# A change to a kernel

A Trainium2 kernel in raw Bass. Each change is traced through the code before it is run; then its result is given, and at the end why.

## The inputs

From the reference program:

~~~python
D_MODEL = 1024
BATCH = 1
SEQ = 512
DEPTH = 2
GRID_W = 64
CTX_LEN = 256
EPS = 1e-6
ROPE_THETA = 10000.0
Q_BLOCK = 128
MIX_HALF = D_MODEL // 2
HEAD_DIM = 64
GQA_Q_HEADS = MIX_HALF // HEAD_DIM
GQA_KV_HEADS = GQA_Q_HEADS // 4
GQA_IN = (GQA_Q_HEADS + 2 * GQA_KV_HEADS) * HEAD_DIM
HG_DK = 128
HG_DV = 128
HG_HEADS = MIX_HALF // HG_DV
HG_W = HG_HEADS * HG_DK
HG_IN = 5 * HG_W
GLA_CHUNK = 64
MLA_HEADS = MIX_HALF // HEAD_DIM
MLA_NOPE = 64
MLA_ROPE = 32
MLA_V = 64
MLA_Q_RANK = 384
MLA_KV_RANK = 256
MLA_IN = MLA_Q_RANK + MLA_KV_RANK + MLA_ROPE
S5_WIDTH = MIX_HALF
S5_GROUP = 16
S5_GROUPS = S5_WIDTH // S5_GROUP
S5_STATE = 64
EVEN_IN = GQA_IN + HG_IN
ODD_IN = MLA_IN + S5_WIDTH
MIX_OUT = 2 * MIX_HALF
PEER_HEADS = 8
PEER_KEYS = 128
N_EXPERTS = PEER_KEYS * PEER_KEYS
PEER_TOPK = 16
PEER_QDIM = 256
PEER_HALF = PEER_QDIM // 2
PEER_BLOCK = 128
N_EVEN = (DEPTH + 1) // 2
N_ODD = DEPTH // 2
kernel_name = 'hybrid_gqa_hgrn2_mla_s5_peer_dit'
~~~

The reference program's inputs, by name, type and shape:

~~~text
x: float32 [1, 512, 1024]
c: float32 [1, 1024]
ctx: float32 [1, 256, 1024]
c_ctx: float32 [1024]
ada_w: float32 [2, 1024, 6144]
ada_b: float32 [2, 6144]
norm1_g: float32 [2, 1024]
norm2_g: float32 [2, 1024]
ev_w_in: float32 [1, 1024, 3328]
ev_w_out: float32 [1, 1024, 1024]
gqa_qn_g: float32 [1, 64]
gqa_kn_g: float32 [1, 64]
hg_lb_logits: float32 [2, 2, 512]
hg_onorm_g: float32 [1, 128]
od_w_in: float32 [1, 1024, 1184]
od_w_out: float32 [1, 1024, 1024]
mla_qa_g: float32 [1, 384]
mla_w_qup: float32 [1, 384, 768]
mla_kva_g: float32 [1, 256]
mla_w_kvup: float32 [1, 256, 1024]
s5_a_re: float32 [1, 2, 32, 64]
s5_a_im: float32 [1, 2, 32, 64]
s5_log_dt: float32 [1, 2, 32]
s5_b_re: float32 [1, 2, 32, 64, 16]
s5_b_im: float32 [1, 2, 32, 64, 16]
s5_c_re: float32 [1, 2, 32, 16, 64]
s5_c_im: float32 [1, 2, 32, 16, 64]
s5_d: float32 [1, 512]
s5_w_glu: float32 [1, 512, 512]
s5_b_glu: float32 [1, 512]
peer_wq: float32 [2, 1024, 2048]
peer_keys: float32 [2, 8, 2, 128, 128]
peer_u: float32 [2, 16384, 1024]
peer_v: float32 [2, 16384, 1024]
final_g: float32 [1024]
~~~

## The kernel

This version passes the check below. Parts that the changes do not touch are left out, as marked.

~~~python
from contextlib import ExitStack
import numpy as np
import concourse.bass as bass
from concourse import mybir
F32 = mybir.dt.float32
F32R = mybir.dt.float32r
U32 = mybir.dt.uint32
ACT = mybir.ActivationFunctionType
ALU = mybir.AluOpType
AX = mybir.AxisListType
P = 128
D = 1024
DK = D // P
CTX, LAT = 256, 512
T = CTX + LAT
GRID_W = 64
EPS = 1e-6
BANK = 512
GQA_Q, GQA_KV, HEAD = 8, 2, 64
GQA_IN = (GQA_Q + 2 * GQA_KV) * HEAD
HG_HEADS = 4
EVEN_IN = GQA_IN + 5 * 512
MLA_H, MLA_NOPE, MLA_ROPE, MLA_V = 8, 64, 32, 64
# ... lines 24 to 29 left out
SLOTS = PEER_H * TOPK
# ... lines 31 to 43 left out
        self.engine, self.sem, self.n = engine, sem, 0
# ... lines 45 to 47 left out
    def settle(self):
        self.engine.wait_ge(self.sem, self.n)
# ... lines 50 to 56 left out
        Arena.uses[name] = n = Arena.uses.get(name, 0) + 1
        return name if n == 1 else f"{name}_{n}"
    def sb(self, name, shape, dt=F32):
        return self.stack.enter_context(self.nc.sbuf_tensor(Arena.fresh(name), shape, dt))
# ... lines 61 to 78 left out
    def __init__(self, a, g, units, ring, sums, turned, width=BANK, rows=None):
        self.g, self.units, self.ring, self.sums, self.at = g, units, ring, sums, turned
# ... lines 81 to 121 left out
        own = Steps(dve, self.scaled)
# ... lines 123 to 152 left out
        block = a.block()
        ps = g.ps
        @block.sync
        def _(sp):
            sp.dma_start(g.ident[:], g.d["k_ident"]).then_inc(const_loaded, 16)
            for j in range(T // P):
                src = g.d["ctx"][0, j * P:(j + 1) * P, :] if j < 2 else g.d["x"][0, (j - 2) * P:(j - 1) * P, :]
                sp.dma_start(tokens[:, j, :], src).then_inc(tile_loaded[j], 16)
# ... lines 161 to 236 left out
def stage_norm(nc, g, layer, which, t0, hi, lo, room, w_view, blocks, latents_first=False, later=None):
# ... lines 238 to 246 left out
    with ExitStack() as stack:
# ... lines 248 to 256 left out
        spent = sq[:, 2:4].rearrange("p k t -> p (k t)")
        mod = later and ModPiece(a, g, *later, 3 * BANK, 4 * BANK,
                                 rows=spent[:, 0:2 * BANK].rearrange("p (r c) -> p r c", r=2))
        block = a.block()
        ps = g.ps
# ... lines 262 to 264 left out
        def _(sp):
            for j in range(mod.n if mod else 0):
                mod.load(sp, j)
            for b, (c0, cols, _) in enumerate(blocks[:W_RING]):
                sp.dma_start(weight_slots(room)[:, b, :, 0:cols], w_view[:, :, c0:c0 + cols]).then_inc(w_loaded, 16)
            sp.wait_ge(w_loaded, 16 * W_RING)
        @block.scalar
        def _(act):
# ... lines 273 to 276 left out
            for k in range(DK):
                for i, (s, b, e) in enumerate(streams):
                    act.wait_ge(scaled, len(streams) * k + i + 1)
                    nc.scalar.activation(hi[:, k, cols(b, e)], x_n[:, k % 2, cols(b, e)], ACT.Identity,
                                         bias=g.mod[:, layer, shift + k, s:s + 1]).then_inc(hi_ready, 1)
# ... lines 282 to 302 left out
        def _(dve):
# ... lines 304 to 321 left out
            def scale(k):
# ... lines 323 to 349 left out
def stage_project_split(nc, g, name, h_hi, h_lo, w_view, blocks, room, kc=DK):
    RING, SLOTS_PS = W_RING, 4
    widest = max(cols for _, cols, _ in blocks)
    units = [(b, kind, place, out) for b, (_, _, us) in enumerate(blocks) for kind, place, out in us]
    with ExitStack() as stack:
# ... lines 355 to 361 left out
        block = a.block()
        ps = g.ps
        @block.sync
        def _(sp):
            for b, (c0, cols, _) in enumerate(blocks):
                if b >= RING:
                    sp.wait_ge(lo_ready, b - RING + 1)
                    sp.dma_start(w_raw[:, b % RING, :, 0:cols], w_view[:, :, c0:c0 + cols])\
                        .then_inc(w_loaded[b % RING], 16)
# ... lines 371 to 409 left out
        ends = {max(u for u in range(len(units)) if units[u][0] == b): b for b in range(len(blocks))}
# ... lines 411 to 413 left out
        def _(dve):
            def lo(b):
                dve.wait_ge(hi_ready, b + 1)
                nc.vector.tensor_tensor(of_block(w_lo, b), of_block(w_raw, b), of_block(w_hi, b).bitcast(F32),
                                        ALU.subtract).then_inc(lo_ready, 1)
# ... lines 419 to 427 left out
        def _(act):
            def hi(b):
# ... lines 430 to 432 left out
                nc.scalar.copy(of_block(w_hi, b), of_block(w_raw, b)).then_inc(hi_ready, 1)
            for b in range(min(RING, len(blocks))):
                hi(b)
            for u in range(len(units)):
                if u % 2:
                    act.wait_ge(summed, u + 1)
                    nc.scalar.copy(units[u][3], result(u)).then_inc(kept_s, 1)
# ... lines 440 to 448 left out
def stage_gqa_heads(nc, g, proj, q_t, k_t, spare, later):
    NT, NH, N = T // P, GQA_Q + GQA_KV, (GQA_Q + GQA_KV) * HEAD
    with ExitStack() as stack:
# ... lines 452 to 461 left out
        block = a.block()
        ps = g.ps
        @block.sync
        def _(sp):
            sp.dma_start(gain[:, 0, :], g.d["gqa_qn_g"].to_broadcast([P, HEAD])).then_inc(loaded, 16)
            sp.dma_start(gain[:, 1, :], g.d["gqa_kn_g"].to_broadcast([P, HEAD])).then_inc(loaded, 16)
            sp.dma_start(rope[:], g.d["k_rope_gqa"]).then_inc(loaded, 16)
            for j in range(mod.n):
                mod.load(sp, j)
        @block.vector
        def _(dve):
# ... lines 473 to 499 left out
            dve.sem_inc(ready, 2)
            for t in range(2, NT):
# ... lines 502 to 517 left out
                dve.sem_inc(ready, 1)
# ... lines 519 to 539 left out
        def _(act):
            act.wait_ge(root_in, 1)
            nc.scalar.activation(rstd[:], rstd[:], ACT.Sqrt).then_inc(rooted, 1)
            for t in range(NT):
# ... lines 544 to 549 left out
                nc.scalar.copy(k_t[:, t * P:(t + 1) * P], ps[:, at + 4 * P:at + 5 * P]).then_inc(kept, 1)
            for j in range(NT // 2, mod.n):
                mod.keep_row(nc, act, j)
def stage_attention(nc, g, units):
    widest = max(u[1].shape[1] for u in units)
    with ExitStack() as stack:
# ... lines 556 to 561 left out
        scores_ready, max_ready, exps_ready, probs_ready, transposed, probs_t_ready, mixed, out_kept, own_v = a.sem(
            "scores_ready", "max_ready", "exps_ready", "probs_ready", "transposed", "probs_t_ready", "mixed",
            "out_kept", "own_v")
        block = a.block()
        ps = g.ps
# ... lines 567 to 575 left out
        def _(pe):
# ... lines 577 to 594 left out
            def mix(p):
                tiles = units[2 * p][1].shape[1] // P
                pe.wait_ge(probs_t_ready, 2 * p + 2)
                if p >= 2:
                    pe.wait_ge(out_kept, p - 1)
# ... lines 600 to 616 left out
        def _(dve):
# ... lines 618 to 632 left out
            def output(p):
                dve.wait_ge(mixed, p + 1)
                nc.vector.tensor_copy(units[2 * p + 1][4], ps[:, output_at(p)]).then_inc(out_kept, 1)
# ... lines 636 to 647 left out
        def _(act):
            def exps(u):
# ... lines 650 to 655 left out
                nc.scalar.activation(probs[:, u % 4, 0:n], scores_at(u, 0, n), ACT.Exp,
                                     bias=neg_max[:, u % 2], accum_out=sums[:, u % 2]).then_inc(exps_ready, 1)
            def keep_turned(u):
# ... lines 659 to 662 left out
                nc.scalar.copy(probs_t[:, u % 4, 0:n], ps[:, TURN:TURN + n]).then_inc(probs_t_ready, 1)
# ... lines 664 to 671 left out
def build(nc, d, out, until=99, keep=None):
# ... lines 673 to 676 left out
    Arena.stages = 0
    g.d, g.out = d, out
    g.keep = keep
    with ExitStack() as stack:
        a = Arena(nc, stack)
        psum = stack.enter_context(nc.psum_tensor("banks", [P, 8 * BANK], F32))
        g.ps = psum
        g.fetched = [nc.alloc_semaphore(f"fetched{r}", num=FETCH_SEM + r) for r in range(RING)]
# ... lines 685 to 690 left out
        g.gs = a.sb("gs", [P, 2, 2, DK, 2])
        g.x_t = a.sb("x_t", [P, DK, T])
        g.cond = a.sb("cond", [P, DK, 2])
        g.pick = g.vec[:, VEC_ROWS:VEC_ROWS + 2]
        stage_load_tokens(nc, g)
        if until >= 1:
# ... lines 697 to 705 stand in the diff
        lb = a.sb("lb", [P, 5, 2, HG_HEADS])
        gate_ready, sig_ready, f_ready, log_ready, lb_in, lb_exp, own_v, cum_done = a.sem(
            "gate_ready", "sig_ready", "f_ready", "log_ready", "lb_in", "lb_exp", "own_v", "cum_done")
        restart, spent = spare[:, 0:2], spare[:, 2:4].rearrange("p k t -> p (k t)")
        mod = ModPiece(a, g, later, [a.sb(f"ada_ring{r}", [P, DK, BANK]) for r in range(2)], 0, BANK,
                       rows=spent[:, 0:2 * BANK].rearrange("p (r c) -> p r c", r=2))
        block = a.block()
        at = VEC["lb"][0]
        logits = g.vec[:, at:at + 16].rearrange("p (d e h) -> p d e h", d=2, e=2)
        @block.sync
        def _(sp):
            for j in range(mod.n):
                mod.load(sp, j)
        @block.tensor
        def _(pe):
            for j in range(mod.n):
                mod.products(nc, pe, j)
                if j:
                    mod.to_channels(nc, pe, j - 1)
            mod.to_channels(nc, pe, mod.n - 1)
        @block.scalar
        def _(act):
# ... lines 728 to 739 stand in the diff
        @block.vector
        def _(dve):
            mod.clear(nc, dve)
            own = Steps(dve, own_v)
            own(nc.vector.tensor_tensor(lb[:, 2], logits[:, :, 0], logits[:, :, 1], ALU.max))
            own.settle()
            for e in range(2):
                nc.vector.tensor_tensor(lb[:, e], logits[:, :, e], lb[:, 2], ALU.subtract).then_inc(lb_in, 1)
# ... lines 748 to 753 left out
            own(nc.vector.tensor_tensor(lb[:, 3], lb[:, 0], lb[:, 1], ALU.add))
            own.settle()
            own(nc.vector.reciprocal(lb[:, 3], lb[:, 3]))
            own.settle()
            own(nc.vector.tensor_tensor(lb[:, 4], lb[:, 0], lb[:, 3], ALU.mult))
            own.settle()
            own(nc.vector.tensor_scalar(lb[:, 3], lb[:, 4], -1.0, 1.0, ALU.mult, ALU.add))
            own.settle()
# ... lines 762 to 776 stand in the diff
                        src, out = src[:, ::-1], out[:, ::-1]
                    last = nc.vector.tensor_tensor_scan(out, restart[:, d][:, ::-1] if d else restart[:, d], src,
                                                        0.0, ALU.mult, ALU.add)
# ... lines 780 to 817 stand in the diff
                if d:
                    sp.wait_ge(pairs_ready, HG_HEADS * NC)
# ... lines 820 to 982 stand in the diff
        sq = a.sb("sq", [P, HG_HEADS, T])
        silu = hg[:, 3]
        NT = T // P
        rstd = a.sb("rstd", [P, HG_HEADS, NT])
        turned = sq[:].rearrange("p h (m t) -> p h m t", t=P)
        squared, summed, root_in, rooted, turn_in, spread, silu_ready, normed, w_loaded, own_v = a.sem(
            "squared", "summed", "root_in", "rooted", "turn_in", "spread", "silu_ready", "normed", "w_loaded",
            "own_v")
        block = a.block()
        ps = g.ps
# ... lines 993 to 995 left out
        def _(sp):
            load_rows(sp, w, w_rows, w_loaded)
            sp.wait_ge(w_loaded, 16 * len(w_rows))
        @block.scalar
        def _(act):
            for h in range(HG_HEADS):
                nc.scalar.activation(sq[:, h], y_t[:, 4 + h], ACT.Square).then_inc(squared, 1)
            act.wait_ge(root_in, 1)
            nc.scalar.activation(rstd[:], rstd[:], ACT.Sqrt).then_inc(rooted, 1)
            nc.scalar.activation(silu, hg[:, 3], ACT.Silu).then_inc(silu_ready, 1)
# ... lines 1006 to 1022 left out
        def _(dve):
# ... lines 1024 to 1032 left out
            for h in range(HG_HEADS):
                nc.vector.tensor_tensor(turned[:, h], g.ident[:].unsqueeze(1).to_broadcast([P, NT, P]),
                                        rstd[:, h].unsqueeze(2).to_broadcast([P, NT, P]), ALU.mult).then_inc(turn_in, 1)
# ... lines 1036 to 1041 left out
        def _(pool):
            pool.wait_ge(silu_ready, 1)
            for h in range(HG_HEADS):
                pool.wait_ge(normed, h + 1)
                nc.gpsimd.tensor_tensor(y_t[:, 4 + h], y_t[:, 4 + h], silu[:, h], ALU.mult)
# ... lines 1047 to 1049 left out
def stage_mix_out(nc, g, layer, y_t, t0, w):
    n = T - t0
    with ExitStack() as stack:
# ... lines 1053 to 1059 left out
        block = a.block()
        ps = g.ps
# ... lines 1062 to 1079 left out
        def _(act):
            def round_w(m):
                if m >= 2:
                    act.wait_ge(summed, m - 1)
                nc.scalar.copy(w_hi[:, m % 2], block_of(m)).then_inc(w_hi_ready, 1)
            round_w(0)
            for k in range(DK):
                nc.scalar.copy(y_hi[:, k], y_t[:, k]).then_inc(y_hi_ready, 1)
            for m in range(1, DK):
                round_w(m)
        @block.vector
        def _(dve):
            def rest_w(m):
                dve.wait_ge(w_hi_ready, m + 1)
                nc.vector.tensor_tensor(w_lo[:, m % 2], block_of(m), w_hi[:, m % 2].bitcast(F32),
                                        ALU.subtract).then_inc(w_lo_ready, 1)
            rest_w(0)
            for k in range(DK):
                dve.wait_ge(y_hi_ready, k + 1)
                nc.vector.tensor_tensor(y_lo[:, k], y_t[:, k], y_hi[:, k].bitcast(F32),
                                        ALU.subtract).then_inc(y_lo_ready, 1)
# ... lines 1101 to 1114 left out
def stage_scores(nc, g, layer, q_t, scores_d, x_d, n):
    NT, G2 = n // P, 2 * PEER_H
    with ExitStack() as stack:
# ... lines 1118 to 1125 left out
        block = a.block()
        ps = g.ps
        @block.sync
        def _(sp):
            sp.dma_start(keys[:], g.d["peer_keys"][layer].rearrange("h s n k -> n (h s) k")).then_inc(loaded, 16)
            sp.dma_start(x_d, g.x_t[:]).then_inc(x_stored, 16)
            for t in range(NT):
                sp.wait_ge(score_ready, t + 1)
                sp.dma_start(scores_d[t], score[:, t % 2]).then_inc(stored[t % 2], 16)
            for b in range(2):
                sp.wait_ge(stored[b], 16 * (NT // 2))
            sp.wait_ge(x_stored, 16)
# ... lines 1138 to 1153 left out
        def _(act):
            act.wait_ge(keys_turned, 1)
            nc.scalar.copy(keys_t[:], ps[:, 0:4 * BANK].rearrange("p (g n) -> p g n", n=P)).then_inc(keys_ready, 1)
            for t in range(NT):
                at = (t % 2) * 4 * BANK
                act.wait_ge(scored, t + 1)
                if t >= 2:
                    act.wait_ge(stored[t % 2], 16 * (t // 2))
                nc.scalar.copy(score[:, t % 2], ps[:, at:at + 4 * BANK].rearrange("p (g n) -> p g n", n=P))\
                    .then_inc(score_ready, 1)
TB, QUAD, HOTS, GROUP = 32, 4, 4, 4
# ... lines 1165 to 1168 left out
class Turns:
    def __init__(self, n, dense):
# ... lines 1171 to 1177 left out
        self.first = 52
        self.step = (self.rows - self.first - 4) / self.quads
        self.end = max(self.rows, self.quad_row(self.quads - 1) + 1)
        steps = [(j * SLOTS, 0, "second", j) for j in range(1, self.fetched)]
        steps += [(self.normal_row(self.order.index(d)), 1, "slots", d) for d in range(dense)]
        steps += [(self.quad_row(q), 2, "quad", q) for q in range(self.quads)]
        self.events, self.at = {}, {}
        for row, _, kind, i in sorted(steps):
# ... lines 1186 to 1197 left out
    def us(self, row):
        steps = min(max(row, 0), (len(self.order) - 1) * 32)
# ... lines 1200 to 1202 left out
def stage_peer_activate(nc, g, layer, hi, lo, scores_d, acts_d, table, plan, expert, weight):
# ... lines 1204 to 1207 left out
    with ExitStack() as stack:
# ... lines 1209 to 1231 left out
        part = a.sb("part", [P, 2, P, TB])
# ... lines 1233 to 1241 left out
        h_ready, turned, ut_ready, acted, gelued, hot_ready, multiplied, kept, first_ready, own_a = a.sem(
# ... lines 1243 to 1249 left out
        block = a.block()
        ps = g.ps
# ... lines 1252 to 1378 left out
        def _(act):
            def turned_out(i, half):
                act.wait_ge(turned, 2 * i + half + 1)
                if i >= 2:
                    act.wait_ge(acted, i - 1)
                c = half * HALF * P
                nc.scalar.copy(u_t[:, i % 2, c:c + BANK], ps[:, TURN + c:TURN + c + BANK]).then_inc(ut_ready, 1)
# ... lines 1386 to 1627 left out
        block = a.block()
        ps = g.ps
        ACC = 4 * BANK
        _, _, col, stream = spans[0]
# ... lines 1632 to 1656 left out
        def _(pool):
            for s in range(plan.rows):
                if s >= V_RING:
                    pool.wait_ge(consumed, s - V_RING + 1)
                t = s // SLOTS
                pool.indirect_dma_start(
                    out=ring[:, s % V_RING, :], out_offset=None, in_=rows_of_v,
                    in_offset=bass.IndirectOffsetOnAxis(ap=expert[:, t, s % SLOTS:s % SLOTS + 1], axis=0))\
                    .then_inc(fetched[s % V_RING], 16)
        @block.scalar
        def _(act):
            for t in range(NG):
                act.wait_ge(consumed, (t + 1) * SLOTS)
                nc.scalar.copy(y_tok[:, t], acc(0)).then_inc(half_kept, 1)
# ... lines 1671 to 1767 left out
def stage_rms_channels(nc, g, x, kc, gain, factor=1.0):
# ... lines 1769 to 1777 left out
        block = a.block()
        ps = g.ps
        SPREAD, SUMS = 0, 2 * BANK
        @block.scalar
        def _(act):
            for k in range(kc):
                nc.scalar.activation(sq[:, k], x[:, k], ACT.Square).then_inc(squared, 1)
            act.wait_ge(root_in, 1)
            nc.scalar.activation(rstd[:], rstd[:], ACT.Sqrt).then_inc(rooted, 1)
# ... lines 1787 to 1833 left out
        k_turned = a.sb("k_turned", [MLA_ROPE, T])
        loaded, product, kept, kept_v, swapped, swap_free, k_ready, own_v = a.sem(
            "loaded", "product", "kept", "kept_v", "swapped", "swap_free", "k_ready", "own_v")
        block = a.block()
        ps = g.ps
        SWAP = 6 * BANK
        units = []
# ... lines 1841 to 1854 left out
        def _(sp):
            sp.dma_start(w_q[:], g.d["mla_w_qup"][0].rearrange("(k p) n -> p k n", p=P)).then_inc(loaded, 16)
            sp.dma_start(w_kv[:], g.d["mla_w_kvup"][0].rearrange("(k p) n -> p k n", p=P)).then_inc(loaded, 16)
            sp.dma_start(rope[:], g.d["k_rope_mla"]).then_inc(loaded, 16)
            sp.dma_start(swap[:], g.d["k_rope_swap"]).then_inc(loaded, 16)
# ... lines 1860 to 1929 left out
def stage_s5(nc, g, u_n, z_t, later):
    N, L = 2 * S5_TILES, S5_L
    with ExitStack() as stack:
# ... lines 1933 to 1937 left out
        steps = a.sb("steps", [P, S5_POWERS + S5_N])
# ... lines 1939 to 1943 left out
        eye = a.sb("eye", [P, S5_C])
# ... lines 1945 to 1982 left out
        block = a.block()
        ps = g.ps
# ... lines 1985 to 2135 left out
        def _(act):
# ... lines 2137 to 2157 left out
            def keep_w(r):
                c, part, four = chunk_of(r)
# ... lines 2160 to 2224 left out
        def _(dve):
# ... lines 2226 to 2255 left out
            def powers():
# ... lines 2257 to 2265 left out
                dve.sem_inc(powers_ready, 1)
            def inputs_held():
# ... lines 2268 to 2295 left out
                dve.sem_inc(powers_ready, 1)
            def held_powers(c):
# ... lines 2298 to 2316 left out
                dve.sem_inc(ba_ready, 1)
            def phases(d):
# ... lines 2319 to 2330 left out
                dve.sem_inc(phase_ready, 1)
            def scan(b):
# ... lines 2333 to 2344 left out
                dve.sem_inc(bu_used, 1)
# ... lines 2346 to 2365 left out
                dve.sem_inc(states_ready, 1)
                if b % 4 == 3:
                    dve.sem_inc(trig_used, 1)
            def keep_kernels():
# ... lines 2370 to 2382 left out
                dve.sem_inc(kernel_kept, 1)
# ... lines 2384 to 2405 left out
def stage_s5_glu(nc, g, z_t, w_out, w_rows):
    with ExitStack() as stack:
# ... lines 2408 to 2411 left out
        block = a.block()
        ps = g.ps
        @block.sync
        def _(sp):
            sp.dma_start(w[:], g.d["s5_w_glu"][0].rearrange("(k p) n -> p k n", p=P)).then_inc(loaded, 16)
            load_rows(sp, w_out, w_rows, w_loaded)
            sp.wait_ge(w_loaded, 16 * len(w_rows))
        @block.tensor
        def _(pe):
            pe.wait_ge(loaded, 16)
            for m in range(4):
                for k in range(4):
                    last = nc.tensor.matmul(ps[:, m * BANK:(m + 1) * BANK], w[:, k, m * P:(m + 1) * P], z_t[:, k],
                                            start=(k == 0), stop=(k == 3))
                last.then_inc(summed, 1)
        @block.scalar
        def _(act):
            for m in range(4):
                act.wait_ge(summed, m + 1)
                at = VEC["s5_bglu"][0] + m
                nc.scalar.activation(gate[:, m], ps[:, m * BANK:(m + 1) * BANK], ACT.Sigmoid,
                                     bias=g.vec[:, at:at + 1]).then_inc(gated, 1)
        @block.vector
        def _(dve):
            dve.wait_ge(summed, 4)
            for m in range(4):
                dve.wait_ge(gated, m + 1)
                nc.vector.tensor_tensor(z_t[:, m], z_t[:, m], gate[:, m], ALU.mult)
def stage_output(nc, g):
    x = g.x_t[:, :, CTX:T]
    at = VEC["final"][0]
# ... lines 2443 to 2447 left out
        block = a.block()
        ps = g.ps
        @block.tensor
        def _(pe):
            for t in range(LAT // P):
                for k in range(DK):
                    last = nc.tensor.transpose(ps[:, t * 1024 + k * P:t * 1024 + (k + 1) * P],
                                               x[:, k, t * P:(t + 1) * P], g.ident[:])
                last.then_inc(turned, 1)
        @block.vector
        def _(dve):
            for t in range(LAT // P):
                dve.wait_ge(turned, t + 1)
                nc.vector.tensor_copy(rows[:, t], ps[:, t * 1024:(t + 1) * 1024]).then_inc(kept, 1)
        @block.sync
        def _(sp):
            for t in range(LAT // P):
                sp.wait_ge(kept, t + 1)
                sp.dma_start(g.out[0, t * P:(t + 1) * P, :], rows[:, t]).then_inc(stored, 16)
            sp.wait_ge(stored, 16 * (LAT // P))
def peer(nc, g, layer, t0, until=99):
    n = T - t0
    spans = [(0, LAT, CTX, 0)] + ([(LAT, T, 0, 1)] if t0 == 0 else [])
    with ExitStack() as stack:
# ... lines 2472 to 2480 left out
        with ExitStack() as inner:
# ... lines 2482 to 2484 left out
            with ExitStack() as scope:
# ... lines 2486 to 2489 left out
                with ExitStack() as early:
# ... lines 2491 to 2493 left out
                    stage_norm(nc, g, layer, 1, t0, hi, lo, room, wq, blocks, latents_first=True,
                               later=None if layer else ([(1, 2), (1, 3)], ring))
# ... lines 2496 to 2501 left out
def layer_even(nc, g, until):
    w_in = g.d["ev_w_in"][0].rearrange("(k p) n -> p k n", p=P)
    with ExitStack() as stack:
        a = Arena(nc, stack)
        y_t = a.sb("y_t", [P, DK, T])
        with ExitStack() as inner:
            b = Arena(nc, inner)
            hg = b.sb("hg", [P, 4, HG_HEADS, T])
            hg_v = b.sb("hg_v", [P, T // P, 512])
            with ExitStack() as scope:
# ... lines 2512 to 2514 left out
                with ExitStack() as early:
# ... lines 2516 to 2518 left out
                    pairs = proj[:, :, 0:512].rearrange("p t (j kv c) -> p t kv j c", j=4, kv=2)
# ... lines 2520 to 2531 left out
                if until >= 2:
                    q_t = c.sb("q_t", [P, 4, T])
                    k_t = c.sb("k_t", [P, T])
                    spare = y_t[:, 0:6].rearrange("p k t -> p (k t)")[:, 0:DK * BANK]
                    stage_gqa_heads(nc, g, proj, q_t, k_t, spare.rearrange("p (k c) -> p k c", k=DK),
                                    [(0, 6), (0, 7), (0, 8), (0, 9)])
                if until >= 3:
                    units = []
                    for t in range(T // P):
                        keys = CTX if t < CTX // P else T
                        for j in range(4):
                            for kv in range(2):
                                rows = slice(64 * kv, 64 * kv + 64)
                                def v(i, kv=kv):
                                    return values[:, i, kv * HEAD:(kv + 1) * HEAD]
                                units.append((q_t[rows, j, t * P:(t + 1) * P], k_t[rows, 0:keys], v, 64 * kv,
                                              y_t[:, j, t * P:(t + 1) * P]))
# ... lines 2549 to 2560 stand in the diff
                rows += [(slice(0, P), k, w_out[k * P:(k + 1) * P, :]) for k in range(4, DK)]
                w = b.sb("w_out", [P, DK, D])
                stage_hgrn2_readout(nc, g, hg, y_t, w, rows)
                if until >= 5:
                    stage_mix_out(nc, g, 0, y_t, 0, w)
    if until >= 6:
        peer(nc, g, 0, 0, until)
def layer_odd(nc, g, until):
    w_in = g.d["od_w_in"][0].rearrange("(k p) n -> p k n", p=P)
    with ExitStack() as stack:
        a = Arena(nc, stack)
        y_t = a.sb("y_t", [P, DK, LAT])
# ... lines 2573 to 2621 left out
def rope_table(rot_dim):
    axis_dim = rot_dim // 2
    inv = np.float32(10000.0) ** (-np.arange(0, axis_dim, 2, dtype=np.float32) / np.float32(axis_dim))
    t = np.arange(LAT)
    angle = np.stack([(t // GRID_W).astype(np.float32)[:, None] * inv,
                      (t % GRID_W).astype(np.float32)[:, None] * inv], 1)
    return np.stack([np.cos(angle), np.sin(angle)]).astype(np.float32)
def constants():
    gqa = rope_table(HEAD).reshape(2, 4, P, 2, 16).transpose(2, 0, 1, 3, 4)
    masks = np.zeros((2, P, NL, P), np.float32)
    key, query = np.arange(P)[:, None], np.arange(P)[None, :]
    for e, m in enumerate(HG_LEVELS):
# ... lines 2634 to 2640 stand in the diff
    sin = sin * np.where(channel // 8 % 2 == 0, -1.0, 1.0).astype(np.float32)[:, None]
    swap = np.zeros((MLA_ROPE, MLA_ROPE), np.float32)
    swap[channel ^ 8, channel] = 1.0
    steps = np.concatenate([np.arange(S5_POWERS), np.arange(S5_N)]).astype(np.float32)
    return {"k_rope_mla": np.ascontiguousarray(np.stack([cos, sin], 1)), "k_rope_swap": swap,
            "k_s5_steps": np.tile(steps, (P, 1)),
            "k_hg_masks": masks.reshape(2, P, NL * P), "k_ident": np.eye(P, dtype=np.float32),
            "k_iota": np.tile(np.arange(P, dtype=np.float32), (P, 1)), "k_rope_gqa": np.ascontiguousarray(gqa)}
# ... lines 2649 to 2660 left out
~~~

## The check

Each version is built for the chip and then run in the instruction-level simulator with its race detector on. The run must end, and the outputs must be finite and agree with the reference within bounds. A version can fail by a data race, a semaphore race, a deadlock, NaN or inf, wrong values, a read of memory that it has not written, or a refusal by the build. The simulator fills memory that was never written with NaN and refuses most reads of bytes that still belong to an earlier tile. The race detector takes semaphore waits and drains, with what follows from them, as order. Queue order serves between TensorE's matmuls and transposes, except in the row-tile case below; on another engine it does not order a compute instruction's write after an earlier compute instruction's read, whatever the distance. It also counts as data races, when nothing orders them, two engines on one PSUM bank and 32-partition quadrant, reads included; two matmuls from different row tiles of one tiling mode into one bank and quadrant; and two Pool instructions in which different Q7 cores both read or both write the same 16 partitions, the cores being counted from each operand's start partition. A wait on an engine's compute instruction covers its earlier compute instructions. Most reads of SBUF or PSUM bytes last written under another tensor's name are refused, padding included.

## Change 1, to the kernel above

~~~diff
--- before.py
+++ after.py
@@ -697,9 +697,9 @@
             layer_even(nc, g, until)
         if until >= 8:
             layer_odd(nc, g, until)
-HG_LEVELS = (64, 32, 16, 8, 4, 2, 1)
+HG_LEVELS = (64, 32, 16, 8, 4, 2)
 NL = len(HG_LEVELS) + 1
-def stage_hgrn2_gates(nc, g, hg, forget, keep_k, cum, spare, later):
+def stage_hgrn2_gates(nc, g, hg, forget, key_cum, cum, spare, later):
     N = HG_HEADS * T
     with ExitStack() as stack:
         a = Arena(nc, stack)
@@ -728,12 +728,14 @@
             act.wait_ge(lb_in, 2)
             nc.scalar.activation(lb[:, 0:2], lb[:, 0:2], ACT.Exp).then_inc(lb_exp, 1)
             for d in range(2):
-                nc.scalar.activation(keep_k[:, d * 4:d * 4 + 4], hg[:, 1 + d], ACT.Sigmoid).then_inc(sig_ready, 1)
+                nc.scalar.activation(key_cum[:, d * 4:d * 4 + 4], hg[:, 1 + d], ACT.Sigmoid).then_inc(sig_ready, 1)
             for d in range(2):
                 act.wait_ge(f_ready, d + 1)
                 if d:
                     act.wait_ge(cum_done, 1)
-                nc.scalar.activation(forget[:], keep_k[:, d * 4:d * 4 + 4], ACT.Ln).then_inc(log_ready, 1)
+                f = key_cum[:, d * 4:d * 4 + 4]
+                nc.scalar.activation(forget[:], f, ACT.Ln).then_inc(log_ready, 1)
+                nc.scalar.activation(f, f, ACT.Ln, bias=1.0, scale=-1.0).then_inc(log_ready, 1)
                 mod.keep_row(nc, act, d)
             for j in range(2, mod.n):
                 mod.keep_row(nc, act, j)
@@ -762,15 +764,13 @@
             for d in range(2):
                 dve.wait_ge(sig_ready, d + 1)
                 for h in range(HG_HEADS):
-                    own(nc.vector.tensor_scalar(keep_k[:, d * 4 + h], keep_k[:, d * 4 + h], lb[:, 3, d, h:h + 1],
+                    own(nc.vector.tensor_scalar(key_cum[:, d * 4 + h], key_cum[:, d * 4 + h], lb[:, 3, d, h:h + 1],
                                                 lb[:, 4, d, h:h + 1], ALU.mult, ALU.add))
                 own.settle()
-                nc.vector.tensor_scalar(keep_k[:, d * 4:d * 4 + 4], keep_k[:, d * 4:d * 4 + 4], 1e-19, None,
-                                        ALU.max).then_inc(f_ready, 1)
+                nc.vector.tensor_scalar(key_cum[:, d * 4:d * 4 + 4], key_cum[:, d * 4:d * 4 + 4], 1e-19, 1.0 - 2.0 ** -24,
+                                        ALU.max, ALU.min).then_inc(f_ready, 1)
             for d in range(2):
-                dve.wait_ge(log_ready, d + 1)
-                own(nc.vector.tensor_scalar(keep_k[:, d * 4:d * 4 + 4], keep_k[:, d * 4:d * 4 + 4], -1.0, 1.0,
-                                            ALU.mult, ALU.add))
+                dve.wait_ge(log_ready, 2 * d + 1)
                 for h in range(HG_HEADS):
                     src, out = forget[:, h], cum[:, d * 4 + h]
                     if d:
@@ -780,38 +780,46 @@
                     if h < HG_HEADS - 1:
                         own(last)
                 last.then_inc(cum_done, 1)
+                dve.wait_ge(cum_done, d + 1)
+                dve.wait_ge(log_ready, 2 * d + 2)
+                own(nc.vector.tensor_tensor(key_cum[:, d * 4:d * 4 + 4], cum[:, d * 4:d * 4 + 4],
+                                            key_cum[:, d * 4:d * 4 + 4], ALU.subtract))
             mod.keep(nc, dve)
-def stage_hgrn2_scan(nc, g, hg, hg_v, keep_k, cum, y_t):
+def stage_hgrn2_scan(nc, g, hg, hg_v, key_cum, cum, y_t):
     NC = T // P
+    LEVELS = len(HG_LEVELS)
     units = [(d, h) for d in range(2) for h in range(HG_HEADS)]
     orders = [list(range(NC)), [1, 0] + list(range(NC - 1, 1, -1))]
+    chunks = [(u, d, h, i, orders[d][i]) for u, (d, h) in enumerate(units) for i in range(NC)]
     with ExitStack() as stack:
         a = Arena(nc, stack)
         masks = a.sb("masks", [P, NL * P])
-        z_even = a.sb("z", [P, len(HG_LEVELS), T])
-        expo = a.sb("expo", [P, 2, T])
-        q_dec_even = a.sb("q_dec", [P, T])
+        z_even = a.sb("z", [P, LEVELS + 2, T])
+        q_decs = a.sb("q_dec", [P, 2, T])
         k_dec = a.sb("k_dec", [P, T])
         k_tok = a.sb("k_tok", [P, T])
         last_decs = a.sb("last_dec", [P, 2, NC])
-        spent = hg[:, 1:3].rearrange("p d h t -> p (d h) t")
-        z_of = (z_even[:], spent[:, 0:len(HG_LEVELS)])
-        q_dec_of = (q_dec_even[:], spent[:, len(HG_LEVELS)])
+        z_of = (z_even[:], hg[:, 1:3].rearrange("p d h t -> p (d h) t"))
         state = a.sb("state", [P, 2, P])
         pairs = a.sb("pairs", [P, 2, NL * P])
-        (mask_loaded, expo_in, expo_out, z_ready, multiplied, k_turned, k_tok_ready, gram_ready, pairs_ready,
+        (mask_loaded, expo_in, expo_out, z_ready, k_dec_ready, k_turned, k_tok_ready, gram_ready, pairs_ready,
          out_ready, out_kept, update_ready, state_ready, own_v) = a.sem(
-            "mask_loaded", "expo_in", "expo_out", "z_ready", "multiplied", "k_turned", "k_tok_ready", "gram_ready",
+            "mask_loaded", "expo_in", "expo_out", "z_ready", "k_dec_ready", "k_turned", "k_tok_ready", "gram_ready",
             "pairs_ready", "out_ready", "out_kept", "update_ready", "state_ready", "own_v")
         block = a.block()
         ps = g.ps
-        E = len(HG_LEVELS) + 2
         GRAM, TURN, OUT, UPD = 0, 4 * BANK, 6 * BANK, 7 * BANK
+        BASE, QDEC, STEPS = LEVELS, LEVELS + 1, LEVELS + 2
+        shares = [range(0, 2), range(2, 4), range(4, 6), range(6, 7), range(7, 8), range(0)]
+        def gram_at(n):
+            return GRAM + n % 2 * 2 * BANK
         def sides(m, x, d):
             v = x.rearrange("p (b i t) -> p b i t", i=2, t=m)
             r = v[:, :, 0, m - 1:m] if d == 0 else v[:, :, 1, 0:1]
             return v[:, :, 1 - d, :], v[:, :, d, :], r.to_broadcast([P, T // (2 * m), m])
-        shares = [range(E * i // NC, E * (i + 1) // NC) for i in range(NC)]
+        def ends(x, d):
+            v = x.rearrange("p (n t) -> p n t", t=P)
+            return v[:, :, 0] if d else v[:, :, P - 1]
         @block.sync
         def _(sp):
             for d in range(2):
@@ -820,163 +828,159 @@
                 sp.dma_start(masks[:], g.d["k_hg_masks"][d]).then_inc(mask_loaded, 16)
         @block.scalar
         def _(act):
+            def decayed_keys(u):
+                d, h = units[u]
+                if u:
+                    act.wait_ge(k_turned, u)
+                last = ends(cum[:, d * 4 + h], d)
+                for c in range(NC):
+                    nc.scalar.activation(k_dec[:, c * P:(c + 1) * P], key_cum[:, d * 4 + h, c * P:(c + 1) * P], ACT.Exp,
+                                         bias=last[:, c:c + 1], scale=-1.0).then_inc(k_dec_ready, 1)
             def exponentials(u, steps):
+                d, h = units[u]
+                z = z_of[u % 2]
                 for e in steps:
-                    act.wait_ge(expo_in, u * E + e + 1)
-                    d, h = units[u]
-                    source = cum[:, d * 4 + h] if e == len(HG_LEVELS) else expo[:, e % 2]
-                    nc.scalar.activation(expo[:, e % 2], source, ACT.Exp).then_inc(expo_out, 1)
-            exponentials(0, range(E))
-            for u, (d, h) in enumerate(units):
+                    if e < QDEC:
+                        act.wait_ge(expo_in, u * QDEC + e + 1)
+                        part = z[:, e] if e < BASE else z[:, BASE:BASE + 2]
+                        nc.scalar.activation(part, part, ACT.Exp).then_inc(expo_out, 1)
+                    else:
+                        if u >= 2:
+                            act.wait_ge(out_ready, (u - 1) * NC)
+                            act.wait_ge(state_ready, (u - 1) * NC)
+                        c = cum[:, d * 4 + h]
+                        nc.scalar.activation(last_decs[:, u % 2], ends(c, d), ACT.Exp).then_inc(expo_out, 1)
+                        nc.scalar.activation(q_decs[:, u % 2], c, ACT.Exp).then_inc(expo_out, 1)
+            def turned_out(u):
                 act.wait_ge(k_turned, u + 1)
+                if u:
+                    act.wait_ge(update_ready, u * NC)
                 nc.scalar.copy(k_tok[:], ps[:, TURN:TURN + T]).then_inc(k_tok_ready, 1)
-                for i, c in enumerate(orders[d]):
-                    if u + 1 < len(units):
-                        exponentials(u + 1, shares[i])
-                    if d == 0:
-                        act.wait_ge(out_ready, u * NC + i + 1)
-                        nc.scalar.copy(y_t[:, 4 + h, c * P:(c + 1) * P], ps[:, OUT:OUT + P]).then_inc(out_kept, 1)
-        @block.gpsimd
-        def _(pool):
-            for u, (d, h) in enumerate(units):
-                q, k = hg[:, 0, h], keep_k[:, d * 4 + h]
-                if u >= 2:
-                    pool.wait_ge(out_ready, (u - 1) * NC)
-                for e in range(E):
-                    x = expo[:, e % 2]
-                    pool.wait_ge(expo_out, u * E + e + 1)
-                    if e < len(HG_LEVELS):
-                        m = HG_LEVELS[e]
-                        nc.gpsimd.tensor_tensor(sides(m, z_of[u % 2][:, e], d)[1], sides(m, x, d)[1],
-                                                sides(m, k, d)[1], ALU.mult).then_inc(multiplied, 1)
-                    elif e == len(HG_LEVELS):
-                        nc.gpsimd.tensor_tensor(q_dec_of[u % 2], x, q, ALU.mult).then_inc(multiplied, 1)
-                    else:
-                        if u:
-                            pool.wait_ge(k_turned, u)
-                        nc.gpsimd.tensor_tensor(k_dec[:], x, k, ALU.mult).then_inc(multiplied, 1)
+            decayed_keys(0)
+            exponentials(0, range(STEPS))
+            turned_out(0)
+            for n, (u, d, h, i, c) in enumerate(chunks):
+                if u + 1 < len(units):
+                    if i == 0:
+                        decayed_keys(u + 1)
+                    exponentials(u + 1, shares[i])
+                    if i == NC - 1:
+                        turned_out(u + 1)
+                if d == 0:
+                    act.wait_ge(out_ready, n + 1)
+                    nc.scalar.copy(y_t[:, 4 + h, c * P:(c + 1) * P], ps[:, OUT:OUT + P]).then_inc(out_kept, 1)
         @block.vector
         def _(dve):
             own = Steps(dve, own_v)
             def prepare(u, steps):
                 d, h = units[u]
-                q, c = hg[:, 0, h], cum[:, d * 4 + h]
-                z, last_dec = z_of[u % 2], last_decs[:, u % 2]
-                last_of = c.rearrange("p (n t) -> p n t", t=P)[:, :, 0:1] if d else \
-                    c.rearrange("p (n t) -> p n t", t=P)[:, :, P - 1:P]
+                q, c, kc = hg[:, 0, h], cum[:, d * 4 + h], key_cum[:, d * 4 + h]
+                z = z_of[u % 2]
                 def differences(e):
-                    if u or e >= 2:
-                        own.settle()
-                        dve.wait_ge(multiplied, u * E + e - 1 if e else u * E)
-                    x = expo[:, e % 2]
-                    if e < len(HG_LEVELS):
+                    if e < BASE:
                         m = HG_LEVELS[e]
-                        cq, ck, r = sides(m, c, d)
-                        xq, xk, _ = sides(m, x, d)
+                        cq, _, r = sides(m, c, d)
+                        _, ck, _ = sides(m, kc, d)
+                        xq, xk, _ = sides(m, z[:, e], d)
                         own(nc.vector.tensor_tensor(xq, cq, r, ALU.subtract))
                         nc.vector.tensor_tensor(xk, r, ck, ALU.subtract).then_inc(expo_in, 1)
-                    elif e == len(HG_LEVELS):
-                        dve.sem_inc(expo_in, 1)
-                    else:
-                        nc.vector.tensor_tensor(x.rearrange("p (n t) -> p n t", t=P), last_of.to_broadcast([P, NC, P]),
-                                                c.rearrange("p (n t) -> p n t", t=P), ALU.subtract).then_inc(expo_in, 1)
-                if u >= 2 and 0 in steps:
-                    dve.wait_ge(out_ready, (u - 1) * NC)
+                    elif e == BASE:
+                        two = "p (b t) -> p b t"
+                        first = c.rearrange(two, t=2)[:, :, d:d + 1].to_broadcast([P, T // 2, 2])
+                        own(nc.vector.tensor_tensor(z[:, BASE].rearrange(two, t=2), c.rearrange(two, t=2), first,
+                                                    ALU.subtract))
+                        nc.vector.tensor_tensor(z[:, BASE + 1].rearrange(two, t=2), first, kc.rearrange(two, t=2),
+                                                ALU.subtract).then_inc(expo_in, 1)
                 if 0 in steps:
+                    if u >= 2:
+                        dve.wait_ge(out_ready, (u - 1) * NC)
                     differences(0)
                 for e in steps:
-                    if e + 1 < E:
-                        differences(e + 1)
-                    dve.wait_ge(expo_out, u * E + e + 1)
-                    x = expo[:, e % 2]
-                    if e < len(HG_LEVELS):
-                        m = HG_LEVELS[e]
-                        own(nc.vector.tensor_tensor(sides(m, z[:, e], d)[0], sides(m, x, d)[0], sides(m, q, d)[0],
-                                                    ALU.mult))
-                        if e == len(HG_LEVELS) - 1:
-                            own.settle()
-                            dve.sem_inc(z_ready, 1)
-                    elif e == len(HG_LEVELS):
-                        own(nc.vector.tensor_copy(last_dec.unsqueeze(2),
-                                                  x.rearrange("p (n t) -> p n t", t=P)[:, :, 0:1] if d else
-                                                  x.rearrange("p (n t) -> p n t", t=P)[:, :, P - 1:P]))
-            prepare(0, range(E))
-            for u, (d, h) in enumerate(units):
-                last_dec = last_decs[:, u % 2]
-                def mask_pairs(i, u=u):
-                    n = u * NC + i
-                    dve.wait_ge(gram_ready, n + 1)
-                    if n >= 2:
-                        dve.wait_ge(out_ready, n - 1)
-                    nc.vector.tensor_tensor(pairs[:, n % 2], ps[:, GRAM + (n % 2) * 1024:GRAM + (n % 2) * 1024 + 1024],
-                                            masks[:], ALU.mult).then_inc(pairs_ready, 1)
-                dve.wait_ge(mask_loaded, 16 * (d + 1))
-                mask_pairs(0)
-                for i, ch in enumerate(orders[d]):
-                    n = u * NC + i
-                    if i + 1 < NC:
-                        mask_pairs(i + 1)
-                    dve.wait_ge(update_ready, n + 1)
-                    if i >= 1:
-                        dve.wait_ge(state_ready, n)
-                    if i == 0:
-                        nc.vector.tensor_copy(state[:, i % 2], ps[:, UPD:UPD + P]).then_inc(state_ready, 1)
+                    differences(e + 1)
+                    dve.wait_ge(expo_out, u * (STEPS + 1) + e + (1 if e < QDEC else 2))
+                    if e < BASE:
+                        xq = sides(HG_LEVELS[e], z[:, e], d)[0]
+                        own(nc.vector.tensor_tensor(xq, xq, sides(HG_LEVELS[e], q, d)[0], ALU.mult))
                     else:
-                        nc.vector.scalar_tensor_tensor(out=state[:, i % 2], in0=state[:, 1 - i % 2],
-                                                       scalar=last_dec[:, ch:ch + 1], in1=ps[:, UPD:UPD + P],
-                                                       op0=ALU.mult, op1=ALU.add).then_inc(state_ready, 1)
-                    if d == 1:
-                        dve.wait_ge(out_ready, n + 1)
-                        out = y_t[:, 4 + h, ch * P:(ch + 1) * P]
-                        nc.vector.tensor_tensor(out, out, ps[:, OUT:OUT + P], ALU.add).then_inc(out_kept, 1)
-                    if u + 1 < len(units):
-                        prepare(u + 1, shares[i])
+                        x = z[:, BASE] if e == BASE else q_decs[:, u % 2]
+                        own(nc.vector.tensor_tensor(x, x, q, ALU.mult))
+                    if e == QDEC:
+                        own.settle()
+                        dve.sem_inc(z_ready, 1)
+            def mask_pairs(n):
+                d = chunks[n][1]
+                dve.wait_ge(gram_ready, n + 1)
+                if n >= 2:
+                    dve.wait_ge(out_ready, n - 1)
+                if n % (len(chunks) // 2) == 0:
+                    dve.wait_ge(mask_loaded, 16 * (d + 1))
+                nc.vector.tensor_tensor(pairs[:, n % 2], ps[:, gram_at(n):gram_at(n) + NL * P], masks[:],
+                                        ALU.mult).then_inc(pairs_ready, 1)
+            prepare(0, range(STEPS))
+            mask_pairs(0)
+            for n, (u, d, h, i, ch) in enumerate(chunks):
+                if n + 1 < len(chunks):
+                    mask_pairs(n + 1)
+                dve.wait_ge(update_ready, n + 1)
+                if i == 0:
+                    nc.vector.tensor_copy(state[:, n % 2], ps[:, UPD:UPD + P]).then_inc(state_ready, 1)
+                else:
+                    dve.wait_ge(state_ready, n)
+                    nc.vector.scalar_tensor_tensor(out=state[:, n % 2], in0=state[:, 1 - n % 2],
+                                                   scalar=last_decs[:, u % 2, ch:ch + 1], in1=ps[:, UPD:UPD + P],
+                                                   op0=ALU.mult, op1=ALU.add).then_inc(state_ready, 1)
+                if d == 1:
+                    dve.wait_ge(out_ready, n + 1)
+                    out = y_t[:, 4 + h, ch * P:(ch + 1) * P]
+                    nc.vector.tensor_tensor(out, out, ps[:, OUT:OUT + P], ALU.add).then_inc(out_kept, 1)
+                if u + 1 < len(units):
+                    prepare(u + 1, shares[i])
         @block.tensor
         def _(pe):
-            for u, (d, h) in enumerate(units):
-                unit = d * 4 + h
-                z, q_dec = z_of[u % 2], q_dec_of[u % 2]
-                pe.wait_ge(multiplied, (u + 1) * E)
+            def turn_keys(u):
+                pe.wait_ge(k_dec_ready, (u + 1) * NC)
                 if u:
                     pe.wait_ge(k_tok_ready, u)
                 for c in range(NC):
                     last = nc.tensor.transpose(ps[:, TURN + c * P:TURN + (c + 1) * P], k_dec[:, c * P:(c + 1) * P],
                                                g.ident[:])
                 last.then_inc(k_turned, 1)
-                def gram(i, u=u, d=d, h=h, unit=unit, z=z):
-                    n = u * NC + i
-                    t = slice(orders[d][i] * P, (orders[d][i] + 1) * P)
-                    at = GRAM + (n % 2) * 1024
-                    if n >= 2:
-                        pe.wait_ge(pairs_ready, n - 1)
-                    for e in range(len(HG_LEVELS)):
-                        nc.tensor.matmul(ps[:, at + e * P:at + (e + 1) * P], z[:, e, t], z[:, e, t],
-                                         start=True, stop=True)
-                    e = NL - 1
-                    nc.tensor.matmul(ps[:, at + e * P:at + (e + 1) * P], keep_k[:, unit, t], hg[:, 0, h, t],
-                                     start=True, stop=True).then_inc(gram_ready, 1)
-                pe.wait_ge(z_ready, u + 1)
-                gram(0)
-                pe.wait_ge(k_tok_ready, u + 1)
-                for i, c in enumerate(orders[d]):
-                    n = u * NC + i
-                    if i + 1 < NC:
-                        gram(i + 1)
-                    v = hg_v[:, c, h * P:(h + 1) * P]
-                    if n:
-                        pe.wait_ge(state_ready, n)
-                    nc.tensor.matmul(ps[:, UPD:UPD + P], k_tok[:, c * P:(c + 1) * P], v, start=True, stop=True)\
-                        .then_inc(update_ready, 1)
-                    pe.wait_ge(pairs_ready, n + 1)
-                    if n:
-                        pe.wait_ge(out_kept, n)
-                    if i:
-                        nc.tensor.matmul(ps[:, OUT:OUT + P], state[:, 1 - i % 2], q_dec[:, c * P:(c + 1) * P],
-                                         start=True, stop=False)
-                    for e in range(NL):
-                        last = nc.tensor.matmul(ps[:, OUT:OUT + P], v, pairs[:, n % 2, e * P:(e + 1) * P],
-                                                start=(i == 0 and e == 0), stop=(e == NL - 1))
-                    last.then_inc(out_ready, 1)
+            def gram(n):
+                u, d, h, i, c = chunks[n]
+                z, at = z_of[u % 2], gram_at(n)
+                t = slice(c * P, (c + 1) * P)
+                if i == 0:
+                    pe.wait_ge(z_ready, u + 1)
+                if n >= 2:
+                    pe.wait_ge(pairs_ready, n - 1)
+                for e in range(NL):
+                    last = nc.tensor.matmul(ps[:, at + e * P:at + (e + 1) * P], z[:, e + (e == BASE), t], z[:, e, t],
+                                            start=True, stop=True)
+                last.then_inc(gram_ready, 1)
+            turn_keys(0)
+            gram(0)
+            for n, (u, d, h, i, c) in enumerate(chunks):
+                if n + 1 < len(chunks):
+                    gram(n + 1)
+                if i == NC - 2 and u + 1 < len(units):
+                    turn_keys(u + 1)
+                v = hg_v[:, c, h * P:(h + 1) * P]
+                if i == 0:
+                    pe.wait_ge(k_tok_ready, u + 1)
+                if n:
+                    pe.wait_ge(state_ready, n)
+                nc.tensor.matmul(ps[:, UPD:UPD + P], k_tok[:, c * P:(c + 1) * P], v, start=True, stop=True)\
+                    .then_inc(update_ready, 1)
+                if n:
+                    pe.wait_ge(out_kept, n)
+                if i:
+                    nc.tensor.matmul(ps[:, OUT:OUT + P], state[:, 1 - n % 2], q_decs[:, u % 2, c * P:(c + 1) * P],
+                                     start=True, stop=False)
+                pe.wait_ge(pairs_ready, n + 1)
+                for e in range(NL):
+                    last = nc.tensor.matmul(ps[:, OUT:OUT + P], v, pairs[:, n % 2, e * P:(e + 1) * P],
+                                            start=(i == 0 and e == 0), stop=(e == NL - 1))
+                last.then_inc(out_ready, 1)
 def stage_hgrn2_readout(nc, g, hg, y_t, w, w_rows):
     with ExitStack() as stack:
         a = Arena(nc, stack)
@@ -2549,12 +2553,12 @@
                     stage_attention(nc, g, units)
             if until >= 4:
                 with ExitStack() as decays:
-                    keep_k, cum = (Arena(nc, decays).sb(name, [P, 2 * HG_HEADS, T]) for name in ("keep_k", "cum"))
+                    key_cum, cum = (Arena(nc, decays).sb(name, [P, 2 * HG_HEADS, T]) for name in ("key_cum", "cum"))
                     with ExitStack() as scope:
                         forget = Arena(nc, scope).sb("forget", [P, HG_HEADS, T])
-                        stage_hgrn2_gates(nc, g, hg, forget, keep_k, cum, y_t[:, 4:DK],
+                        stage_hgrn2_gates(nc, g, hg, forget, key_cum, cum, y_t[:, 4:DK],
                                            [(0, 10), (0, 11), (1, 0), (1, 1)])
-                    stage_hgrn2_scan(nc, g, hg, hg_v, keep_k, cum, y_t)
+                    stage_hgrn2_scan(nc, g, hg, hg_v, key_cum, cum, y_t)
                 w_out = g.d["ev_w_out"][0]
                 rows = [(slice(64 * kv, 64 * kv + 64), j, w_out[256 * kv + 64 * j:256 * kv + 64 * j + 64, :])
                         for kv in range(2) for j in range(4)]
@@ -2634,7 +2638,8 @@
         same = key // (2 * m) == query // (2 * m)
         masks[0, :, e] = same & (key // m % 2 == 0) & (query // m % 2 == 1)
         masks[1, :, e] = same & (key // m % 2 == 1) & (query // m % 2 == 0)
-    masks[:, :, NL - 1] = np.eye(P)
+    masks[0, :, NL - 1] = (key // 2 == query // 2) & (key <= query)
+    masks[1, :, NL - 1] = (key // 2 == query // 2) & (key >= query)
     mla = rope_table(MLA_ROPE)
     cos, sin = (np.stack([mla[w], mla[w]], 2).reshape(LAT, MLA_ROPE).T for w in range(2))
     channel = np.arange(MLA_ROPE)
~~~

### Trace

1. Hunks, in order.
- `HG_LEVELS` drops level 1, so `NL` goes from 8 to 7. `keep_k` becomes `key_cum`.
- Gates, ScalarE: the sigmoid goes to `key_cum`. Two `Ln` per direction, the second in place on `f`, and two `log_ready` increments.
- Gates, VectorE: the clamp gains an upper bound, waits use `2 * d + 1` and `2 * d + 2`, and a subtract makes `cum - ln k`.
- Scan: `expo`, the Pool block and `multiplied` go. `z` has 8 rows, `q_decs` 2 slots, and `k_dec_ready` is new. ScalarE, VectorE and TensorE loops are rewritten over `chunks` 0 to 47.
- The caller is renamed. The last mask becomes a triangle inside pairs of 2.

2. Shapes and space. `z_of[1]` is `hg[:, 1:3]`, 2 x 4 = 8 rows, and `LEVELS + 2` = 8. Masks, z, expo and q_dec took 4096 + 21504 + 6144 + 3072 = 34816 bytes. Masks, z and q_dec now take 3584 + 24576 + 6144 = 34304, and `pairs` shrinks too. A gram is 7 x 128 = 896 columns at 0 or 1024, in banks 0-1 or 2-3, with no single matmul crossing a bank. TURN uses banks 4-5, OUT 6 and UPD 7. Space and layout hold.

3. Gates, direction 0. VectorE clamps `f` and raises `f_ready` to 1. ScalarE waits for it, then issues:
`nc.scalar.activation(forget[:], f, ACT.Ln).then_inc(log_ready, 1)`
`nc.scalar.activation(f, f, ACT.Ln, bias=1.0, scale=-1.0).then_inc(log_ready, 1)`
The first reads `key_cum[:, 0:4]`, and the second reads and writes the same bytes. Is the second's write ordered after the first's read? ScalarE has no wait between the two lines. The wait `f_ready` stands before both, and the first's `log_ready` increment is waited on only by VectorE (`2 * d + 1`). The check states that queue order on an engine other than TensorE does not order a write after an earlier read, whatever the distance. The second instruction's own read and write are one instruction and raise nothing, but the first's read is another instruction's. The pair is unordered.

4. Could an indirect path close it? `cum_done` is waited on at d = 1 before both `Ln`, so it comes after the d = 0 pair and before the d = 1 pair. `mod.keep_row` follows both lines. No VectorE step sits between the two that ScalarE must wait for. The old code rewrote these bytes on VectorE behind `dve.wait_ge(log_ready, d + 1)`, an order that is gone. The Trainium skill's ScalarE and PSUM pages call the queue strict FIFO, but the Vector engine page shows that same-engine queue order without a semaphore does not make dependent accesses safe, for a ScalarE accumulator too. The suspicion stands for d = 0 and d = 1.

5. Remaining gates. The scan reads `forget` after `log_ready` 1 (3 for d = 1). `cum_done` protects `forget` against the d = 1 overwrite. The subtract waits for `cum_done` d+1 and `log_ready` 2d+2, so the scans have landed and both `Ln` are finished. Values: `f` is at most 1 - 2^-24, so 1 - f is at least 2^-24 and its log about -16.6, finite. Bias and scale are a legal immediate pair by the Trainium skill's ScalarE page; how the builder lowers a float bias is not printed.

6. Scan counts. `expo_in` rises for e = 0..6, 7 per unit, matching `u * QDEC + e + 1`. `expo_out` rises 7 + 2 = 9 per unit, matching `u * (STEPS + 1)`; at e = 7 the wait is 9u + 9, covering both `last_decs` and `q_decs`. `differences(7)` and `differences(8)` fall through. `k_dec_ready` is 6 per unit against `(u + 1) * NC`. All agree.

7. Slot reuse. At u = 2, `differences(0)` waits for `out_ready` 6, past every unit 0 gram. Unit 0's VectorE multiplies reach it through `z_ready`. `q_decs` and `last_decs` wait for `out_ready` 6 and `state_ready` 6. `k_dec` is rewritten after `k_turned`; `k_tok` after `update_ready` u*6. State: at n = 6 (i = 0) VectorE writes `state[:, 0]`, which n = 5 read. `update_ready` 7 follows PE's `state_ready` 6, which covers that read and OUT 5 as an earlier TensorE instruction. Here an indirect path exists, unlike in step 3.

8. Waiting cycles. At n = 4, VectorE runs `prepare(1, [7])` and raises `z_ready` to 2; at n = 5, `mask_pairs(6)` needs `gram(6)`, which needs that value. ScalarE at n = 5 runs `turned_out(1)`: `k_turned` 2 came from PE at n = 4, and `update_ready` 6 needs `state_ready` 5, from VectorE at n = 4. At n = 23 `mask_pairs(24)` waits for `mask_loaded` 32; SP issues it after `pairs_ready` 24, reached at n = 22. At n = 47 nothing further is prepared. No cycle.

9. Arithmetic. A key half is exp(r - cum + ln k) = k·exp(r - cum). In the base rows the second key's exponent is at most about 43.7, so exp stays near 1e19 and masked products remain finite. `z[:, e + (e == BASE), t]` puts keys on the output partitions, as the mask's `key <= query` expects. For d = 1 the first index is 1 and the mask turns to `key >= query`. The values are sound.

10. Weighing. The scan rewrite closes in counts, reuse and values. The gates hold one unordered pair on every schedule: `Ln` reading `f`, then `Ln` writing `f` on ScalarE. It lies before the scan stage, so it would be met first. The forecast is a data race on `key_cum`. What remains open is whether the detector reports this adjacent pair as the check's wording says.

Verdict before the run: it fails with a data race (chance of passing: 22 in 100).

### Result

The version passed the check. It also gave the right result on a Trainium2 chip.

## Why change 1 passed

A near version failed with a data race:

~~~text
PsumBankConflict: PSUM bank conflict (core 0): PE WRITE(banks) and the earlier DVE READ(banks) both use PSUM bank 7, partitions 0-31, and nothing orders them: the earlier instruction is DVE instruction #410 and engine PE is only synchronized with DVE instructions through #408.
Prior Instruction I-4635 : DVE TensorCopy wait:S[update_ready]>=1 out=[dt.float32@state_set:[[256, 128], [1, 128]]] in=[dt.float32@banks_set+3584:[[4096, 128], [1, 128]]]  update:S[state_ready]++1
[cut]
~~~

From that version to this one (the hunks that bear on the fault; one other is left out):

~~~diff
--- before.py
+++ after.py
@@ -814,8 +814,4 @@
         def gram_at(n):
             return GRAM + n % 2 * 2 * BANK
-        def out_at(n):
-            return ps[:, OUT + n % 2 * P:OUT + n % 2 * P + P]
-        def update_at(n):
-            return ps[:, UPD + n % 2 * P:UPD + n % 2 * P + P]
         def sides(m, x, d):
             v = x.rearrange("p (b i t) -> p b i t", i=2, t=m)
@@ -928,14 +924,14 @@
                 dve.wait_ge(update_ready, n + 1)
                 if i == 0:
-                    nc.vector.tensor_copy(state[:, n % 2], update_at(n)).then_inc(state_ready, 1)
+                    nc.vector.tensor_copy(state[:, n % 2], ps[:, UPD:UPD + P]).then_inc(state_ready, 1)
                 else:
                     dve.wait_ge(state_ready, n)
                     nc.vector.scalar_tensor_tensor(out=state[:, n % 2], in0=state[:, 1 - n % 2],
-                                                   scalar=last_decs[:, u % 2, ch:ch + 1], in1=update_at(n),
+                                                   scalar=last_decs[:, u % 2, ch:ch + 1], in1=ps[:, UPD:UPD + P],
                                                    op0=ALU.mult, op1=ALU.add).then_inc(state_ready, 1)
                 if d == 1:
                     dve.wait_ge(out_ready, n + 1)
                     out = y_t[:, 4 + h, ch * P:(ch + 1) * P]
-                    nc.vector.tensor_tensor(out, out, out_at(n), ALU.add).then_inc(out_kept, 1)
+                    nc.vector.tensor_tensor(out, out, ps[:, OUT:OUT + P], ALU.add).then_inc(out_kept, 1)
                 if u + 1 < len(units):
                     prepare(u + 1, shares[i])
@@ -972,17 +968,16 @@
                 if i == 0:
                     pe.wait_ge(k_tok_ready, u + 1)
-                if n >= 2:
-                    pe.wait_ge(state_ready, n - 1)
-                nc.tensor.matmul(update_at(n), k_tok[:, c * P:(c + 1) * P], v, start=True, stop=True)\
+                if n:
+                    pe.wait_ge(state_ready, n)
+                nc.tensor.matmul(ps[:, UPD:UPD + P], k_tok[:, c * P:(c + 1) * P], v, start=True, stop=True)\
                     .then_inc(update_ready, 1)
-                if n >= 2:
-                    pe.wait_ge(out_kept, n - 1)
+                if n:
+                    pe.wait_ge(out_kept, n)
                 if i:
-                    pe.wait_ge(state_ready, n)
-                    nc.tensor.matmul(out_at(n), state[:, 1 - n % 2], q_decs[:, u % 2, c * P:(c + 1) * P],
+                    nc.tensor.matmul(ps[:, OUT:OUT + P], state[:, 1 - n % 2], q_decs[:, u % 2, c * P:(c + 1) * P],
                                      start=True, stop=False)
                 pe.wait_ge(pairs_ready, n + 1)
                 for e in range(NL):
-                    last = nc.tensor.matmul(out_at(n), v, pairs[:, n % 2, e * P:(e + 1) * P],
+                    last = nc.tensor.matmul(ps[:, OUT:OUT + P], v, pairs[:, n % 2, e * P:(e + 1) * P],
                                             start=(i == 0 and e == 0), stop=(e == NL - 1))
                 last.then_inc(out_ready, 1)
~~~

The easiest place to break was the reuse of PSUM banks 6 and 7 on every chunk. TensorE writes `ps[:, UPD:UPD + P]`, VectorE reads it into `state`, and the next chunk writes it again. Here `if n:` / `pe.wait_ge(state_ready, n)` stands before each update matmul, so all n earlier reads have finished. `pe.wait_ge(out_kept, n)` does the same for OUT, whether ScalarE (d = 0) or VectorE (d = 1) reads it.

The near version alternated two 128-column slices of one bank through `update_at(n)` and waited only from `n >= 2`, for `state_ready` n - 1. The message's DVE TensorCopy waits for `update_ready` >= 1 and reads at offset 3584, which is 7 x 512: chunk 0. The PE write is then the update matmul of n = 1, which had no `state_ready` wait: only `update_at` writes bank 7 in this stage, and from n = 2 on the wait covers chunk 0's read. Different columns do not help: the check and the Trainium skill's PSUM page both count bank and 32-partition quadrant. Its `out_at` slices had the same gap in bank 6 (not run as a failure).

The `Ln` pair that the trace blamed stands in this version and was not reported. The printed part of the near version's diff does not touch it either (one hunk is left out), and that run also reached the scan. Why the detector accepts it is not printed.

The trace in hindsight. The forecast built on steps 3 and 4 went wrong on `nc.scalar.activation(f, f, ACT.Ln, bias=1.0, scale=-1.0)`. The missing semaphore between the two lines was read correctly, and the check's wording about a write after an earlier read supports the suspicion; the run did not report this pair, which does not show that queue order orders it. Step 4 then leaned on the Vector engine page, whose measurement is of a read after a write. The pair here is a write after a read of the same elements, on a queue that the PSUM page calls strict FIFO. Neither page gives a measurement of harm for such a pair, and the chip run was right. Step 4 also credited the strict FIFO statement to the ScalarE page, which does not make it; the PSUM page does.

Step 10 called the pair unordered "on every schedule" and ranked it first, while its last sentence left open whether the detector reports it.

Step 7 checked `state`, `q_decs` and `k_tok`, but no step asked who still reads banks 6 and 7 when TensorE writes them again. The printed waits `pe.wait_ge(state_ready, n)` and `pe.wait_ge(out_kept, n)` would have closed that. The counts of steps 2, 6 and 8 hold on recounting.

To carry over. When a TensorE output alternates with a VectorE or ScalarE read, check that the wait before each write covers the latest read of that whole bank and quadrant, since two halves of one bank are not two buffers. A chip hazard measured for a read after a write is not by itself evidence of harm for a same-engine write after a read, but the check's wording does not take queue order as order for such a write either.
